# A change to a kernel

A Trainium2 kernel in raw Bass. Each change is traced through the code before it is run; then its result is given, and at the end why.

## The inputs

From the reference program:

~~~python
D_MODEL = 1024
BATCH = 1
SEQ = 512
DEPTH = 2
CHUNK = 64
HEAD_DIM = 64
ATT_HEADS = 6
ATT_WIDTH = ATT_HEADS * HEAD_DIM
ATT_LEFT_CHUNKS = 8
ATT_BAND = (ATT_LEFT_CHUNKS + 1) * CHUNK
REL_CLIP = 128
CONV_WIDTH = D_MODEL // 4
CONV_KERNEL = 31
RET_HEADS = 6
RET_WIDTH = RET_HEADS * HEAD_DIM
D_MIX = ATT_WIDTH + CONV_WIDTH + RET_WIDTH
D_IN = 3 * ATT_WIDTH + 2 * CONV_WIDTH + 4 * RET_WIDTH
SPLITS = (ATT_WIDTH, 2 * ATT_WIDTH, 3 * ATT_WIDTH,
          3 * ATT_WIDTH + 2 * CONV_WIDTH,
          3 * ATT_WIDTH + 2 * CONV_WIDTH + RET_WIDTH,
          3 * ATT_WIDTH + 2 * CONV_WIDTH + 2 * RET_WIDTH,
          3 * ATT_WIDTH + 2 * CONV_WIDTH + 3 * RET_WIDTH)
D_FF = 4 * D_MODEL
ROPE_BASE = 10000.0
EPS = 1e-6
NEG_INF = -1e30
DEPTH_2 = 1
N_HEADS = 8
V_DIM = 2 * HEAD_DIM
ROPE_THETA = 10000.0
Q_BLOCK = 128
SSM_GROUP = 16
SSM_GROUPS = 32
SSM_WIDTH = SSM_GROUP * SSM_GROUPS
SSM_STATE = 64
DT_MIN = 0.001
DT_MAX = 0.1
D_FF_2 = 2816
CONV_WIDTH_2 = 3
def setup_inputs(seed=0):
    out = dict(first_inputs(seed))
    for name, value in second_inputs(seed + 1).items():
        if name != "x":
            out[name + "_2"] = value
    return out
def setup_inputs(seed=0):
    import zlib
    import numpy as np
    out = dict(_drawn_inputs(seed))
    spreads = {}
    factors = {'norm_mlp_pre': 2.988,
     'norm_mlp_post': 3.139,
     'conv_ln_g': 3.327,
     'conv_ln_b': 3.584,
     'norm1_gain_2': 8.0,
     'q_norm_gain_2': 8.0,
     'k_norm_gain_2': 8.0,
     'lambda_q1_2': 8.0,
     'lambda_k1_2': 8.0,
     'lambda_q2_2': 64.0,
     'lambda_k2_2': 64.0,
     'subln_gain_2': 28.855,
     'ssm_a_re_2': 64.0,
     'ssm_a_im_2': 64.0,
     'ssm_log_dt_2': 64.0,
     'ssm_b_re_2': 64.0,
     'ssm_b_im_2': 64.0,
     'ssm_c_re_2': 64.0,
     'ssm_c_im_2': 64.0,
     'b_glu_2': 36.384,
     'norm2_gain_2': 7.668,
     'conv_b_2': 7.76}
    for name, (base, spread) in spreads.items():
        noise = np.random.default_rng([zlib.crc32(name.encode()), seed]).standard_normal(out[name].shape)
        drawn = base * np.exp(spread * noise) if base else spread * noise
        out[name] = __import__('jax').numpy.asarray(drawn.astype(out[name].dtype))
    for name, factor in factors.items():
        out[name] = (out[name] * factor).astype(out[name].dtype)
    return out
~~~

## The kernel

This version passes the check below. Parts that the changes do not touch are left out, as marked.

~~~python
from contextlib import ExitStack
import numpy as np
import concourse.bass as bass
from concourse import mybir
ALU = mybir.AluOpType
ACT = mybir.ActivationFunctionType
AX_X = mybir.AxisListType.X
F32 = mybir.dt.float32
F32R = mybir.dt.float32r
P = 128
T = 512
NT = T // P
D = 1024
KD = D // P
EPS = 1e-6
DEPTH = 2
HD = 64
# ... lines 18 to 22 left out
TAPS = 31
D_FF = 4096
GROUP = 512
UNIT = 2048
KU = UNIT // GROUP
# ... lines 28 to 41 left out
LC = dict(g_mlp=0, g_next=KD, g_mix_post=2 * KD, g_mlp_post=3 * KD, conv_w=4 * KD, conv_b=4 * KD + CB * TAPS)
# ... lines 43 to 51 left out
IN_GROUPS = [("cu", 3 * W3, 2 * CW, 4), ("aq", 0, W3, 3), ("ak", W3, W3, 3), ("av", 2 * W3, W3, 0),
# ... lines 53 to 63 left out
SUB = 4
N_SUB = T // SUB
# ... lines 66 to 69 left out
PER_PAIR = dict(
    w_hi=2)
PER_PASS = dict(
    act_step=8, free0=2, free1=2, free2=2, free3=2, free4=4, free5=4, free6=4, free7=4, full0=2,
    full1=2, full2=2, full3=2, full4=4, full5=4, full6=4, full7=4, h_hi=8, h_lo=8, half_done=2,
    split_ready=8, w_loaded0=64, w_loaded1=64)
PER_PASS_2 = dict(
    dve_step=8, free0=2, free1=2, free2=2, free3=2, free4=4, free5=4, free6=4, free7=4, full0=2,
# ... lines 78 to 87 stand in the diff
    def at(self, name):
        return self.base.get(name, 0) + self.n.get(name, 0)
    def up(self, name, k=1):
        self.n[name] = self.n.get(name, 0) + k
        return self.at(name)
# ... lines 93 to 102 left out
def apart(eng, sem, value, seen):
    eng.wait_ge(sem, value)
    eng.sem_inc(seen, 1)
# ... lines 106 to 129 left out
def build(nc, a, out):
    with ExitStack() as ctx:
        m = memory(nc)
        m.bank = [ctx.enter_context(nc.psum_tensor(f"bank{i}", [P, T], F32)) for i in range(4)]
# ... lines 134 to 138 left out
        block = ctx.enter_context(nc.Block())
# ... lines 140 to 143 left out
        def _(pool):
            low_parts(pool, m, s)
        @block.tensor
        def _(pe):
            products(pe, m, s)
        @block.scalar
        def _(act):
            functions(act, a, m, s)
        @block.vector
        def _(dve):
            arithmetic(dve, m, s)
SEMAPHORES = [
# ... lines 156 to 168 left out
    "w_loaded0", "w_loaded1",
    "w_hi",
    "split_ready",
# ... lines 172 to 177 stand in the diff
    "lo_piece",
    "eps_row",
    "gate_sig", "in_ready", "in_scaled",
    "conv_step",
    "act_step", "dve_step",
    "table_scaled",
    "rotated", "swapped0", "swapped1",
# ... lines 185 to 208 left out
def memory(nc):
    top = [nc.sbuf_base]
    def put(name, shape, dt=F32, at=None):
        size = 4 * int(np.prod(shape[1:]))
        if at is None:
            at = (top[0] + 63) // 64 * 64
            top[0] = at + size
        assert at + size <= nc.sbuf_usable_end, (name, at + size, nc.sbuf_usable_end)
        return nc.alloc_sbuf_tensor_at(name, shape, dt, offset=at)
# ... lines 218 to 227 stand in the diff
    m.cmat = put("cmat", [P, 5, P])
    m.ident, m.avg256, m.blk64, m.avg128, m.rot = (m.cmat[:, i, :] for i in range(5))
    m.rope = put("rope", [P, 2, T])
    m.cos, m.sin = m.rope[:, 0, :], m.rope[:, 1, :]
    m.lcol = put("lcol", [P, N_LC])
    m.q_scale = put("q_scale", [P, 2, 8, NT], at=top[0] - 4 * N_LC)
# ... lines 234 to 245 stand in the diff
    top[0] = (top[0] + 63) // 64 * 64
    m.gate = put("gate", [P, 4, T])
    late_at = top[0]
    top[0] += 4 * 4 * T
    assert top[0] <= nc.sbuf_usable_end, top[0]
    def ar(name, shape, kb, dt=F32):
        assert kb * 1024 + 4 * int(np.prod(shape[1:])) <= ARENA_KB * 1024, name
# ... lines 253 to 258 stand in the diff
    m.v = ar("v", [P, NT, W3], 12)
    m.rqT = ar("rqT", [P, B3, T], 18)
    m.rkT = ar("rkT", [P, B3, T], 24)
# ... lines 262 to 270 left out
    m.h_hi = [ar(f"h_hi{i}", [P, 4, T], 16 * i, F32R) for i in range(2)]
    m.h_lo = [ar(f"h_lo{i}", [P, 4, T], 8 + 16 * i, F32R) for i in range(2)]
# ... lines 273 to 286 left out
    m.turn = [ar(f"turn{i}", [P, NS, TURN_A + TURN_B], 24 + 1.5 * i) for i in range(3)]
# ... lines 288 to 294 left out
    m.both = ar("both", [P, T], 14)
# ... lines 296 to 325 left out
        for to, of in parts:
# ... lines 327 to 329 left out
    def into(k, width, lo=0, n=None):
# ... lines 331 to 345 left out
        for g, (_, c0, n, _) in enumerate(IN_GROUPS):
# ... lines 347 to 358 left out
        def up(g, _):
            column_group(a["w_up"], l, g * GROUP)
# ... lines 361 to 370 left out
    for to, of in ((m.b_pow[:, 0], a["bmat"]), (m.braw[:], a["braw"]), (m.rope[:], a["rope2"]),
                   (m.lam4[:].rearrange("p r d -> p (r d)"), a["lam4"].to_broadcast([P, 4 * HD]))):
# ... lines 373 to 388 left out
    def up(g, _):
        for r in range(0, D, KU * P):
            load(*[(into(KU, GROUP, i * G2, G2), rows(a["w_up_2"], 0, r, KU, g * G2 + i * D_FF_2, G2)) for i in range(2)])
# ... lines 392 to 398 left out
def low_parts(pool, m, s):
# ... lines 400 to 410 left out
    def lo(n=UNIT):
        slot = unit[0] % 2
        unit[0] += 1
        pool.wait_ge(s["w_hi"], c.up("w_hi"))
        pool.tensor_tensor(m.w_lo[slot][:, 0:n], m.raw[slot][:, 0:n], m.w_hi[slot][:, 0:n].bitcast(F32),
                           ALU.subtract).then_inc(s["split_ready"], 1)
# ... lines 417 to 419 left out
    def add_squares(*which):
        for n in which:
            if n == 1:
                pool.wait_ge(s["squares_made"], c.up("squares_made", 2))
                ins = pool.tensor_tensor(m.sums[:], m.squares[0][:], m.squares[1][:], ALU.add)
            else:
                pool.wait_ge(s["squares_made"], c.up("squares_made"))
                pool.wait_ge(s["squares_added"], c.at("squares_added"))
                ins = pool.tensor_tensor(m.sums[:], m.sums[:], m.squares[n % 4][:], ALU.add)
            ins.then_inc(s["squares_added"], 1)
            c.up("squares_added")
            if n == KD - 2:
                c.up("squares_made")
    def pre_norm():
        lo()
        add_squares(1, 2, 3, 4, 5, 6)
        lo()
# ... lines 437 to 439 left out
        pool.tensor_tensor(x, x, m.rrow[:].rearrange("p (o n) -> p o n", o=1).to_broadcast(shape), ALU.mult).then_inc(s["in_scaled"], 1)
    def link(ins):
        ins.then_inc(s["pool_step"], 1)
        pool.wait_ge(s["pool_step"], c.up("pool_step"))
# ... lines 444 to 472 left out
    def turns(b):
        shape = [P, 4, TURN_A, TURN_B]
        wide = lambda x: x[:].rearrange("p (s a b) -> p s a b", s=4, a=TURN_A)
        sin, cos, both = wide(m.sin_n[b]), wide(m.cos_n[b]), wide(m.both if b else m.both_first)
        of = slice(4 * b, 4 * b + 4)
# ... lines 478 to 491 left out
        pool.sem_inc(s["turned"], 1)
    def whole(steps):
        for _ in steps:
            pass
    def layer(l):
        widths = [KU * n for _, _, n, _ in IN_GROUPS for _ in range(2)]
        for i, n in enumerate(widths[3:]):
            lo(n)
            if i == 2:
                scale_rows(m.qT[:])
            if i == 4:
# ... lines 503 to 514 stand in the diff
        else:
            for _ in range(4):
                lo()
            for _ in output_tables():
                lo()
            lo()
            for _ in turns(0):
                lo()
# ... lines 523 to 531 stand in the diff
    lo()
    add_squares(3, 4, 5, 6)
    lo()
    for l in range(DEPTH):
        layer(l)
    lo()
# ... lines 538 to 544 left out
    for _ in range(4):
# ... lines 546 to 548 left out
    for _ in range(left % 2):
# ... lines 550 to 556 left out
    for _ in range(left % 2):
        lo()
    passes(pool, c, left // 2, PER_PAIR, pair)
def products(pe, m, s):
    c = Counts()
    bank = m.bank
# ... lines 563 to 567 left out
    def fill(b):
        pe.wait_ge(s[f"free{b}"], c.up(f"free{b}"))
    def emptied(*banks):
        for b in banks:
            pe.wait_ge(s[f"free{b}"], c.at(f"free{b}") + 1)
    def next_unit():
        pe.wait_ge(s["split_ready"], c.up("split_ready"))
        unit[0] += 1
        return (unit[0] - 1) % 2
    def accumulate(b, o, pairs, first, last, end):
        steps = [(k, i) for k in pairs for i in range(3)]
        if first:
            fill(b)
        for n, ((lh, ll, rh, rl), i) in enumerate(steps):
            mm = pe.matmul(o, ll if i == 2 else lh, rl if i == 1 else rh,
                           start=first and n == 0, stop=last and n == len(steps) - 1)
        if last:
            mm.then_inc(s[f"full{b}"], 1)
        elif end:
            mm.then_inc(s["half_done"], 1)
        if between:
            between.pop(0)()
    def weights(slot, ku, n):
        return tuple(w[slot][:, 0:ku * n].rearrange("p (k n) -> p k n", k=ku) for w in (m.w_hi, m.w_lo))
    def parts_ready():
        pe.wait_ge(s["act_lo"], c.up("act_lo", KU))
    def feature_major(nb, units=2, n=GROUP, first_bank=0, ah=m.act_hi, al=m.act_lo, ku=KU, parts=1, first=None, ready=None, skip=0, to=None):
        to = to or range(first_bank, first_bank + nb)
        for u in range(skip, units):
            if ready:
                ready()
            uh, ul = first if first and u == 0 else (ah, al)
            wh, wl = weights(next_unit(), ku, n * parts)
            for part in range(parts):
                for b in range(nb):
                    cols = slice(part * n + b * P, part * n + (b + 1) * P)
# ... lines 604 to 619 stand in the diff
        pe.wait_ge(s["squares_added"], c.up("squares_added", KD - 2))
        pe.wait_ge(s["squares_made"], c.up("squares_made", KD))
        for t in range(NT):
            for part, x in enumerate((m.sums, m.squares[(KD - 1) % 4])):
                mm = pe.matmul(bank[b][:, t:t + 1], x[:, t * P:(t + 1) * P], m.per_d, start=(part == 0), stop=(part == 1))
        mm.then_inc(s[f"full{b}"], 1)
    def spread_rows(b, column):
        fill(b)
        pe.wait_ge(s["cmat_loaded"], 16)
        pe.wait_ge(s["rstd"], c.up("rstd"))
# ... lines 630 to 646 stand in the diff
            if k == 0 and pieces:
                wh, wl = weights(unit[0] % 2, KU, GROUP)
                unit[0] += 1
            elif k % KU == 0:
                wh, wl = weights(next_unit(), KU, GROUP)
            if pieces and k < KU - 1:
                pe.wait_ge(s["lo_piece"], c.up("lo_piece"))
            if pieces and k == KU - 1:
                pe.wait_ge(s["split_ready"], c.up("split_ready"))
            pe.wait_ge(s["act_lo"], c.up("act_lo"))
            for b in range(4):
                if k == KD - 1 and b == 0:
                    mean_columns(MEAN_PRE)
                if k == KD - 1 and b == 2:
                    spread_rows(ROOT_PRE, m.rstd)
                cols = slice(b * P, (b + 1) * P)
                for i in range(3):
                    mm = pe.matmul(bank[b][:], (wl if i == 2 else wh)[:, k % KU, cols], (m.act_lo if i == 1 else m.act_hi)[:, k, :],
                                   start=(k == 0 and i == 0), stop=(k == KD - 1 and i == 2))
                if k == KD - 1:
# ... lines 667 to 672 stand in the diff
    def head(h):
        return slice(HD * (h % 2), HD * (h % 2) + HD)
    def retention():
        for i in range(RETENTION_STEPS):
            if LAG <= i < PAIR_STEPS + LAG:
# ... lines 678 to 682 left out
                for comp in range(2):
                    h = 2 * p + comp
                    mm = pe.matmul(bank[b][head(h), j * P:T], m.rv[:, j, h * HD:(h + 1) * HD], m.pr[:, 2 * (i % 2) + comp, 0:T - j * P],
                                   start=(j == 0), stop=(j == NT - 1))
                if j == NT - 1:
                    mm.then_inc(s[f"full{b}"], 1)
# ... lines 689 to 734 left out
    def conv_norm(i):
        for stage in CONV_NORM.get(i, ()):
            if stage in (MEAN, VARIANCE):
                fill(CONV_BANK)
                if stage == VARIANCE:
                    pe.wait_ge(s["squared"], c.up("squared", CB))
                for k in range(CB):
                    mm = pe.matmul(bank[CONV_BANK][:], m.avg256, m.conv[:, k, :] if stage == MEAN else m.sig[:, k, :],
                                   start=(k == 0), stop=(k == CB - 1))
                mm.then_inc(s[f"full{CONV_BANK}"], 1)
    def layer(l):
        made = {}
        def slot(g, steps):
            for i in steps:
                if i == 0:
                    wait_made("av")
                    pe.wait_ge(s["in_scaled"], c.up("in_scaled", 2))
                    c.up("in_scaled")
                attention(i)
                conv_norm(i)
        def wait_made(name):
            for b, value in made.pop(name, []):
                pe.wait_ge(s[f"free{b}"], value)
        between.extend([lambda: None] * (2 * (3 + 3 + 4)))
# ... lines 759 to 765 stand in the diff
                token_major(n)
            made[name] = [(b, c.at(f"free{b}") + 1) for b in BANKS[name]]
        emptied(0, 1, 2, 3)
# ... lines 769 to 776 stand in the diff
                first_group()
            else:
                feature_major(4)
# ... lines 780 to 786 stand in the diff
    emptied(1)
    for _ in range(BUSY[2]):
        pe.matmul(bank[1][:, 0:P], m.scol[:, 0:P], m.scol[:, 0:P], start=True, stop=True)
# ... lines 790 to 792 left out
    first_group(pieces=True)
    strips = [slice(32 * q, 32 * q + 32) for q in range(4)]
    def spread():
# ... lines 796 to 798 left out
        for blk in range(4):
            for q in range(4):
                for part, row in ((0, POW_RE), (1, POW_IM)):
                    mm = pe.matmul(bank[4 + part][strips[q], blk * P:(blk + 1) * P],
                                   m.par[:, row, 4 * blk + q:4 * blk + q + 1].to_broadcast([P, 32]), m.ident, start=True, stop=True)
                    if blk == 3 and q == 3:
                        mm.then_inc(s[f"full{4 + part}"], 1)
    def short_response():
# ... lines 807 to 809 left out
        for blk in range(4):
            for part, table in enumerate(m.ctab):
                for q in range(4):
                    i = 4 * blk + q
                    mm = pe.matmul(bank[6][strips[q], blk * P:(blk + 1) * P], m.braw[:, part, i, :], table[:, 0:SUB, i, :],
# ... lines 815 to 882 left out
        mm = pe.matmul(bank[7][:, t * P:(t + 1) * P], m.eps_col[:, t:t + 1].to_broadcast([P, P]), m.ident, start=True, stop=True)
# ... lines 884 to 890 left out
    feature_major(4, 1, ah=m.u_hi, al=m.u_lo, to=GLU_BANKS)
# ... lines 892 to 894 left out
        feature_major(4, 1, ah=m.g_hi, al=m.g_lo, to=PROJ_BANKS)
    gate_weights = []
    def gate_piece(n):
        blk, half = gate_part(n)
        if n % 4 == 0:
            gate_weights[:] = weights(next_unit(), KD, G2)
        wh, wl = gate_weights
        cols = slice(blk % 2 * P, (blk % 2 + 1) * P)
# ... lines 903 to 910 left out
    for i in range(n_steps + 4):
# ... lines 912 to 916 left out
        if 3 <= i < n_steps + 3:
            h, t = divmod(i - 3, NT)
            to = TURN_BANKS[i % 2]
            pe.wait_ge(s["probs_scaled"], c.up("probs_scaled"))
            fill(to)
            for kc in range(t + 1):
                mm = pe.transpose(bank[to][:, kc * P:(kc + 1) * P], m.att[(i - 3) % 4][:, kc * P:(kc + 1) * P], m.ident)
            mm.then_inc(s[f"full{to}"], 1)
        if meant(i) is not None:
            o_mean(meant(i))
        if 4 <= i < n_steps + 4:
# ... lines 928 to 931 left out
            for kc in range(t + 1):
                mm = pe.matmul(bank[7][:, t * P:(t + 1) * P], m.v2[:, kc, h * P:(h + 1) * P],
                               m.pt2[(i - 4) % 2][:, kc * P:(kc + 1) * P], start=(kc == 0), stop=(kc == t))
            if t == NT - 1:
                mm.then_inc(s["full7"], 1)
# ... lines 937 to 939 left out
    feature_major(4, ah=m.a_hi, al=m.a_lo, ready=parts_ready)
    feature_major(4, ah=m.a_hi, al=m.a_lo)
    feature_major(4, first=(m.s_hi, m.s_lo), ready=parts_ready)
    feature_major(4, first=(m.s_hi, m.s_lo), first_bank=4)
    def up(g, i):
        if isinstance(g, int) and g == 0:
            first_group()
        else:
            feature_major(4)
    def down(g, i):
# ... lines 950 to 958 stand in the diff
GATE_STEPS = [*range(28), 29, 31, 33, 34]
def gate_part(n):
    unit, part = divmod(n, 4)
    within, half = divmod(part, 2) if n < 28 else (part % 2, part // 2)
# ... lines 963 to 969 left out
def normed(i):
# ... lines 971 to 973 left out
def attention_slots():
    slots, p = [], 0
    for g, (_, _, _, nb) in list(enumerate(IN_GROUPS))[4:]:
        for n in range(2 * (nb or NT)):
            turn = {7: 0, 8: 1, 11: 2, 13: 3, 15: 4, 17: 5}.get(p)
            slots.append((g, n % (nb or NT), n >= (nb or NT), [p], turn))
            p += 1
    g, b, done, steps, turn = slots[-1]
# ... lines 982 to 999 left out
MEAN, CENTER, VARIANCE, ROOT, SCALE, HIGH, LOW = range(7)
# ... lines 1001 to 1006 left out
CONV_BANK = 3
# ... lines 1008 to 1038 left out
def functions(act, a, m, s):
# ... lines 1040 to 1046 left out
    bank = m.bank
# ... lines 1048 to 1050 left out
    def use(*banks):
        for b in banks:
            c.up(f"full{b}")
            c.up(f"free{b}")
    def full(b):
        use(b)
        act.wait_ge(s[f"full{b}"], c.at(f"full{b}"))
    def freed(b):
        act.wait_ge(s[f"free{b}"], c.at(f"free{b}"))
    def link(ins, name="act_step"):
        ins.then_inc(s[name], 1)
        act.wait_ge(s[name], c.up(name))
    def hi(done=None, n=UNIT, dmas=1):
        slot = unit[0] % 2
        unit[0] += 1
        act.wait_ge(s[f"w_loaded{slot}"], c.up(f"w_loaded{slot}", 16 * dmas))
        if done == "half":
            act.wait_ge(s["half_done"], c.up("half_done"))
        elif done is not None:
            act.wait_ge(s[f"full{done}"], c.at(f"full{done}"))
        act.activation(m.w_hi[slot][:, 0:n], m.raw[slot][:, 0:n], ACT.Copy).then_inc(s["w_hi"], 1)
    def evac(b, to, func=ACT.Copy, n=T, **kw):
        full(b)
        act.activation(to, bank[b][:, 0:n], func, **kw).then_inc(s[f"free{b}"], 1)
    def inverse_root(b, y, yy, eps=m.eps):
        full(b)
        link(act.activation(y, bank[b][:], ACT.Ln, bias=eps))
        link(act.activation(y, y, ACT.Exp, scale=-0.5))
        act.activation(yy, y, ACT.Square).then_inc(s["rough_root"], 1)
    def square(n, x):
        if n >= 4:
            act.wait_ge(s["squares_added"], c.at("squares_added") + max(1, n - 4))
        act.activation(m.squares[n % 4][:], x, ACT.Square).then_inc(s["squares_made"], 1)
        if n == KD - 1:
            c.up("squares_added", KD - 2)
# ... lines 1086 to 1094 stand in the diff
        act.wait_ge(s["param_dve"], N_PARAM_MAG)
        act.activation(par[:, MAG, :], par[:, RATE, :], ACT.Exp).then_inc(s["param_act"], 1)
    def directions():
        par = m.par
        act.wait_ge(s["param_dve"], N_PARAM_ARG)
        act.activation(par[:, SIN, :], par[:, SIN_ARG, :], ACT.Sin, scale=-TWO_PI).then_inc(s["param_act"], 1)
        act.activation(par[:, COS, :], par[:, COS_ARG, :], ACT.Sin, scale=-TWO_PI, bias=m.half_pi).then_inc(s["param_act"], 1)
    def turn_tables():
        act.wait_ge(s["param_dve"], N_PARAM_TABLE)
        act.activation(m.sin_t[:], m.sin_t[:], ACT.Sin, scale=-TWO_PI).then_inc(s["trig_ready"], 1)
# ... lines 1105 to 1123 stand in the diff
            act.wait_ge(s[f"x_loaded{k}"], 16)
            if k >= 3:
                act.wait_ge(s["act_lo"], k - 2)
            act.activation(bank[NEW[k % 3]][:], m.x[:, k, :], ACT.Copy)
            copy_hi(m.act_hi[:, k, :], m.x[:, k, :], scale=gain(k))
            square(k, m.x[:, k, :])
# ... lines 1130 to 1138 left out
            if k == 2:
                hi()
                act.dma_start(m.cmat[:], a["cmat"]).then_inc(s["cmat_loaded"], 16)
# ... lines 1142 to 1149 left out
    def new(k):
        return bank[NEW[k % 3]][:]
    def copy_hi(to, of, name="act_hi", **kw):
# ... lines 1153 to 1155 left out
        to = BANKS[name][b]
# ... lines 1157 to 1193 left out
            act.sem_inc(s["free6"], 1)
# ... lines 1195 to 1234 left out
    def gain(name, cols=m.lcol, at=LC):
        return lambda k: cols[:, at[name] + k:at[name] + k + 1]
    def swap_halves(n):
        x, half = (m.rqT[:, n, :] if n < B3 else m.rkT[:, n - B3, :]), HD // 2
# ... lines 1239 to 1245 left out
    def layer(l):
# ... lines 1247 to 1254 left out
        for g in range(1, 4):
# ... lines 1256 to 1258 left out
            name, _, _, nb = IN_GROUPS[g]
# ... lines 1260 to 1262 left out
        for g, b, done, steps, turn in attention_slots():
# ... lines 1264 to 1270 left out
            for n in swaps(g, b + (IN_GROUPS[g][3] or NT) * done):
                swap_halves(n)
        retention()
        act.preload_act_table_set(SQRT)
        for g in range(D // GROUP):
# ... lines 1276 to 1291 stand in the diff
                act.wait_ge(s["full3"], c.at("full3"))
                hi()
            else:
                hi("half")
            for b in range(4):
                freed(b)
                link(act.activation(m.hid[:, b, :], m.hid[:, b, :], ACT.Square))
                act.activation(m.h_hi[i][:, b, :], m.hid[:, b, :], ACT.Copy).then_inc(s["h_hi"], 1)
            if isinstance(g, int) and g == 0:
                for half in range(2):
                    act.activation(m.f[:, 4 * half:4 * half + 4, :].rearrange("p k t -> p (k t)"),
                                   m.eps.to_broadcast([P, 4 * T]), ACT.Copy, scale=0.0).then_inc(s["f_clear"], 1)
        def down(g, i):
# ... lines 1305 to 1324 stand in the diff
    first_norm(gain("g0", m.scol, SC))
    layers(act, c, layer)
    use(0, 1, 2, 4, 5)
    full(3)
    hi()
    full(7)
    act.activation(m.e_mean[0:HD, :], m.avg128[0:HD, :], ACT.Copy, scale=2.0 / HD)
    act.activation(m.e_parts[0:HD, :], bank[7][0:HD, :], ACT.Copy).then_inc(s["eps_row"], 1)
# ... lines 1333 to 1335 left out
    def block_out(b, j):
# ... lines 1337 to 1341 left out
        if j == KD - 1:
            act.wait_ge(s["turned"], 4)
        act.activation(m.q_square[j % 4][:], bank[b][:], ACT.Square).then_inc(s["q_squared"], 1)
        gain = m.lam[:, 6:7] if j < KD else m.scol[:, SC["kg"]:SC["kg"] + 1]
        act.activation(block_of(j), bank[b][:], ACT.Copy, scale=gain).then_inc(s[f"free{b}"], 1)
# ... lines 1347 to 1350 left out
        half = HD // 2
# ... lines 1352 to 1355 left out
        root, power = m.q_scale[:], m.q_power[:]
        act.wait_ge(s["q_columns"], 2)
        link(act.activation(root, m.q_mean[:], ACT.Ln))
        link(act.activation(root, root, ACT.Exp, scale=-0.5))
# ... lines 1360 to 1384 left out
        act.sem_inc(s["free6"], 1)
# ... lines 1386 to 1514 left out
    def up(g, i):
        if not isinstance(g, int) or g:
            hi(7, dmas=2)
            hi("half", dmas=2)
            act.wait_ge(s["h_lo"], c.at("h_lo"))
        for b in range(4):
            full(b)
            if b == 3 and (not isinstance(g, int) or g):
                hi(dmas=2)
            act.wait_ge(s["up_scaled"], c.up("up_scaled"))
            act.activation(m.hid[:, b, :], bank[b][:], ACT.Identity, scale=column(g, b, 2), bias=column(g, b, 3)
                           ).then_inc(s["tap0"], 1)
        for b in range(2):
            freed(b)
            act.activation(m.hid[:, b, :], m.hid[:, b, :], ACT.Silu).then_inc(s["silu2"], 1)
        for b in range(2):
            act.wait_ge(s["h32"], c.up("h32"))
            copy_hi(m.h_hi[i][:, b, :], m.hid2[:, b, :], "h_hi")
        c.up("h_lo", 2)
# ... lines 1534 to 1537 left out
def arithmetic(dve, m, s):
    c = Counts()
    bank = m.bank
    for i in range(8):
        c.up(f"free{i}")
    def use(*banks):
        for b in banks:
            c.up(f"full{b}")
            c.up(f"free{b}")
    def full(b):
        use(b)
        dve.wait_ge(s[f"full{b}"], c.at(f"full{b}"))
    def freed(b):
        dve.wait_ge(s[f"free{b}"], c.at(f"free{b}"))
    def link(ins, name="dve_step"):
        ins.then_inc(s[name], 1)
        dve.wait_ge(s[name], c.up(name))
    def wait(name, k=1):
        dve.wait_ge(s[name], c.up(name, k))
    def inverse(b, to):
        use(b)
        freed(b)
        dve.reciprocal(to, m.std).then_inc(s["rstd"], 1)
        c.up("rstd")
    def new(k):
        return bank[NEW[k % 3]][:]
    def split(k, of, gain):
        wait("act_hi")
# ... lines 1566 to 1595 stand in the diff
        use(ROOT_PRE)
        freed(ROOT_PRE)
    def gain(name, cols=m.lcol, at=LC):
        return lambda k: cols[:, at[name] + k:at[name] + k + 1]
    def taps():
        for j in range(TAPS):
            for b in range(CB):
                w = m.lcol[:, LC["conv_w"] + b * TAPS + j:LC["conv_w"] + b * TAPS + j + 1]
                y, sums = m.ypad[:, b, j:j + T], bank[6 + b][:]
                if j:
                    dve.wait_ge(s["conv_step"], c.at("conv_step") - 1)
                    to = sums if j < TAPS - 1 else m.conv[:, b, :]
                    ins = dve.scalar_tensor_tensor(to, y, w, sums, ALU.mult, ALU.add)
                else:
                    ins = dve.tensor_scalar(sums, y, w, m.lcol[:, LC["conv_b"] + b:LC["conv_b"] + b + 1], ALU.mult, ALU.add)
                ins.then_inc(s["conv_step"], 1)
                c.up("conv_step")
    def rotation(n):
        x, part = (m.rqT[:, n, :] if n < B3 else m.rkT[:, n - B3, :]), m.sig[:, n % 2, :]
        wait(f"swapped{n % 2}", 4 * 16)
        dve.tensor_tensor(part, part, m.sin, ALU.mult).then_inc(s["dve_step"], 1)
        c.up("dve_step")
        link(dve.tensor_tensor(x, x, m.cos, ALU.mult))
        dve.tensor_tensor(x, x, part, ALU.add).then_inc(s["rotated"], 1)
        c.up("rotated")
    def retention():
        copied = {}
# ... lines 1623 to 1674 left out
    def refine(b, y, yy, eps=m.eps):
# ... lines 1676 to 1693 left out
                dve.tensor_tensor(x, x, m.gT[:, item - 1, :], ALU.mult).then_inc(s["normed"], 1)
# ... lines 1695 to 1704 left out
                    dve.tensor_tensor(x, x, bank[CONV_BANK][:], ALU.subtract).then_inc(s["centred" if k < CB - 1 else f"free{CONV_BANK}"], 1)
# ... lines 1706 to 1712 left out
                    dve.scalar_tensor_tensor(x, x, -0.5, rstd, ALU.mult, ALU.mult).then_inc(s["normed"], 1)
# ... lines 1714 to 1716 left out
    def at(name):
        assert c.at("param_dve") == name, (c.at("param_dve"), name)
# ... lines 1719 to 1781 left out
        for to, p0, p1, op in ((C_RE, br, li, ALU.add), (C_IM, li, br, ALU.subtract)):
# ... lines 1783 to 1786 left out
    def layer(l):
# ... lines 1788 to 1800 left out
        for name, _, _, _ in IN_GROUPS[1:4]:
            use(*BANKS[name])
        wait("bias_loaded", 6 * 16)
        link(dve.tensor_scalar(m.btab[:], m.btab[:], -8.0, None, ALU.mult))
        link(dve.memset(m.btab[0:HD, :, T - HD:T], MASKED), "table_scaled")
        wait("rope_loaded", 16)
# ... lines 1807 to 1809 left out
        for p, (g, b, done, steps, turn) in enumerate(attention_slots()):
# ... lines 1811 to 1817 left out
            if turn is not None:
                rotation(turn)
            if p >= 18:
                next(parameters, None)
# ... lines 1822 to 1829 stand in the diff
                dve.wait_ge(s["h_lo"], c.at("h_lo"))
            for b in range(4):
                full(b)
                dve.scalar_tensor_tensor(m.hid[:, b, :], bank[b][:], 0.0, m.rrow[:], ALU.max, ALU.mult).then_inc(s[f"free{b}"], 1)
            for b in range(4):
                freed(b)
                if isinstance(g, int) and g == 0 and b == 3:
                    wait("f_clear", 2)
                low(m.h_lo[i][:, b, :], m.hid[:, b, :], m.h_hi[i][:, b, :], "h_hi", "h_lo")
        def down(g, i):
            for half in range(2):
                for b in range(4):
                    freed(4 + b)
                    full(4 + b)
                    sums = m.f[:, 4 * half + b, :]
                    dve.tensor_tensor(sums, sums, bank[4 + b][:], ALU.add).then_inc(s[f"free{4 + b}"], 1)
# ... lines 1846 to 1851 stand in the diff
    dve.wait_ge(s["const_loaded"], 16)
    dve.wait_ge(s["eps_loaded"], 16)
# ... lines 1854 to 1859 left out
    dve.sem_inc(s["arena_free"], 1)
# ... lines 1861 to 1864 left out
    for b in range(4):
        full(b)
        dve.tensor_tensor(m.uT[:, b, :].rearrange("p (j n) -> p j n", j=SUB), in_order(bank[b][:]), in_order(m.rrow[:]),
                          ALU.mult).then_inc(s[f"free{b}"], 1)
        freed(b)
        dve.sem_inc(s["u_ready"], 1)
# ... lines 1871 to 1873 left out
    dve.tensor_tensor(m.e_parts[lo_rows, :], bank[7][lo_rows, :], m.e_parts[lo_rows, :].bitcast(F32), ALU.subtract).then_inc(s["free7"], 1)
# ... lines 1875 to 1879 left out
        ins = dve.tensor_tensor_reduce(m.lam4[:, 2 * i, :], m.lam4[:, 2 * i, :], m.lam4[:, 2 * i + 1, :], 1.0, 0.0,
                                       ALU.mult, ALU.add, m.lam[:, i:i + 1])
# ... lines 1882 to 1898 left out
    dve.sem_inc(s["free4"], 1)
    dve.sem_inc(s["free5"], 1)
    dve.wait_ge(s["x_parked"], 16)
    for x in m.state:
        ins = dve.memset(x[:, :, 0:1], 0.0)
# ... lines 1904 to 1913 left out
            dve.tensor_tensor(by_strip(w0), re, by_strip(cos), ALU.mult).then_inc(s["dve_step"], 1)
# ... lines 1915 to 1947 left out
        eps = m.eps_col.rearrange("p (j t) -> p j t", j=1).to_broadcast([P, 8, NT])
        mean = bank[7][:, 0:8 * NT].rearrange("p (j t) -> p j t", t=NT)
        dve.scalar_tensor_tensor(m.q_mean[:, n], eps, 1.0 / P, mean, ALU.mult, ALU.add).then_inc(s["free7"], 1)
# ... lines 1951 to 1954 left out
        root, power = m.q_scale[:], m.q_power[:]
# ... lines 1956 to 1962 left out
        dve.tensor_tensor(partner, partner, m.sin, ALU.mult).then_inc(s["dve_step"], 1)
# ... lines 1964 to 1967 left out
        root, x = m.q_root[j % 2][:], m.k2[:, j, :]
# ... lines 1969 to 1991 left out
        for block, stage in state_step(p):
# ... lines 1993 to 2083 left out
        dve.tensor_tensor(bank[k][:], m.x[:, k, :], bank[k][:], ALU.add).then_inc(s["x_new"], 1)
# ... lines 2085 to 2099 left out
        def scale(b):
            full(b)
            dve.tensor_tensor(bank[b][:], bank[b][:], m.rrow[:], ALU.mult).then_inc(s["up_scaled"], 1)
# ... lines 2103 to 2107 left out
        before = not isinstance(g, int) or g
# ... lines 2109 to 2147 left out
    half = HD // 2
    def table(inv):
        ang = (pos[None, :] * inv.astype(f)[:, None]).astype(f).astype(np.float64)
        full = np.tile(ang, (P // half, 1))
# ... lines 2152 to 2172 left out
    g_next = np.concatenate([g["norm_mix_pre"][1:], g["norm1_gain_2"]], 0)
# ... lines 2174 to 2212 left out
~~~

## The check

Each version is built for the chip and then run in the instruction-level simulator with its race detector on. The run must end, and the outputs must be finite and agree with the reference within bounds. A version can fail by a data race, a semaphore race, a deadlock, NaN or inf, wrong values, a read of memory that it has not written, or a refusal by the build. The simulator fills memory that was never written with NaN and refuses most reads of bytes that still belong to an earlier tile.

## Change 1, to the kernel above

~~~diff
--- before.py
+++ after.py
@@ -78,10 +78,10 @@
     full1=2, full2=2, full3=2, full4=4, full5=4, full6=4, full7=4, h32=4, h_hi=4, h_lo=4, half_done=2,
     silu2=4, split_ready=6, tap0=8, up_scaled=8, w_loaded0=96, w_loaded1=96)
 PER_LAYER = dict(
-    act_hi=24, act_lo=24, act_step=40, att_turned=24, centred=1, f_done=8, free0=25, free1=23, free2=17,
-    free3=18, free4=37, free5=36, free6=46, free7=20, full0=25, full1=23, full2=17, full3=18, full4=37,
-    full5=36, full6=46, full7=20, half_done=18, in_scaled=3, layer_loaded=16, normed=5, rotated=6,
-    silu=2, squares_added=24, w_loaded0=416, w_loaded1=416, x_kept=16, x_new=16)
+    act_hi=24, act_lo=24, act_step=40, att_turned=24, centred=1, f_done=8, free0=23, free1=23, free2=17,
+    free3=18, free4=39, free5=40, free6=50, free7=24, full0=23, full1=23, full2=17, full3=18, full4=39,
+    full5=40, full6=50, full7=24, half_done=18, in_scaled=3, layer_loaded=16, normed=5, post_summed=4, rotated=6,
+    silu=2, squares_added=12, w_loaded0=416, w_loaded1=416, x_kept=16, x_new=16)
 class Counts:
     def __init__(self):
         self.base, self.n, self.saved = {}, {}, []
@@ -172,6 +172,7 @@
     "slot_seen", "scores_seen",
     "half_done",
     "squares_made", "squares_added", "rstd",
+    "post_squared", "post_summed", "post_rooted", "diag_made",
     "act_hi", "act_lo",
     "x_new", "f_done",
     "x_kept",
@@ -218,10 +219,10 @@
     m = Memory()
     m.act_hi = put("act_hi", [P, KD, T], F32R)
     m.act_lo = put("act_lo", [P, KD, T], F32R)
+    m.w_hi = [put(f"w_hi{i}", [P, UNIT], F32R) for i in range(2)]
+    m.w_lo = [put(f"w_lo{i}", [P, UNIT], F32R) for i in range(2)]
     arena = (top[0] + 63) // 64 * 64
     top[0] = arena + ARENA_KB * 1024
-    m.w_hi = [put(f"w_hi{i}", [P, UNIT], F32R) for i in range(2)]
-    m.w_lo = [put(f"w_lo{i}", [P, UNIT], F32R) for i in range(2)]
     m.x = put("x", [P, KD, T])
     x_at = top[0] - 4 * NT * D
     m.raw = [put(f"raw{i}", [P, UNIT]) for i in range(2)]
@@ -234,12 +235,13 @@
     m.scol = put("scol", [P, N_SC])
     m.kcol = put("kcol", [P, 3])
     m.eps, m.half_pi, m.per_d = (m.kcol[:, i:i + 1] for i in range(3))
-    m.small = put("small", [P, 40])
+    m.small = put("small", [P, 56])
     m.tmul = put("tmul", [P, TURN_A + TURN_B])
     m.std, m.rstd_post, m.rstd = m.small[:, 0:4], m.small[:, 4:8], m.small[:, 8:12]
     m.nmax, m.rowsum, m.rcp = m.small[:, 12:16], m.small[:, 16:20], m.small[:, 20:24]
     m.lam = m.small[:, 24:32]
     m.eps_col = m.small[:, 32:36]
+    m.half_sums, m.post_sum, m.post_std = m.small[:, 40:48], m.small[:, 48:52], m.small[:, 52:56]
     m.par = put("par", [P, N_PAR, NS])
     m.rrow = put("rrow", [P, T])
     m.sin_t, m.cos_t = (put(f"turn_table{i}", [P, NS, TURN_A + TURN_B]) for i in range(2))
@@ -253,6 +255,7 @@
         return put(name, shape, dt, at=arena + int(kb * 1024))
     m.squares = [ar(f"squares{i}", [P, T], 4 + 2 * i) for i in range(4)]
     m.sums = ar("sums", [P, T], 12)
+    m.diag = ar("diag", [P, NT, P], 14)
     m.f = ar("f", [P, KD, T], 40)
     m.qT = ar("qT", [P, B3, T], 0)
     m.kT = ar("kT", [P, B3, T], 6)
@@ -503,12 +506,8 @@
                 scale_rows(m.kT[:])
         lo()
         scale_rows(m.gT[:])
-        lo()
-        lo()
-        add_squares(1, 2, 3)
-        lo()
-        lo()
-        add_squares(4, 5, 6)
+        for _ in range(4):
+            lo()
         pre_norm()
         if l < DEPTH - 1:
             passes(pool, c, U_MLP // 2 - 2, PER_PAIR, pair)
@@ -523,9 +522,7 @@
             for _ in range(U_MLP - 4 - 4 - 15 - 3):
                 lo()
         lo()
-        add_squares(1, 2, 3)
         lo_pieces()
-        add_squares(4, 5, 6)
         pre_norm()
     lo_pieces()
     add_squares(1, 2)
@@ -604,16 +601,16 @@
                     accumulate(to[b], bank[to[b]][:],
                                [(wh[:, k, cols], wl[:, k, cols], uh[:, u * ku + k, :], ul[:, u * ku + k, :]) for k in range(ku)],
                                u == 0, u == units - 1, b == nb - 1)
-    def token_major(n, to=(0, 1, 2, 3)):
-        for u in range(2):
+    def token_major(n, to=(0, 1, 2, 3), skip=0):
+        for u in range(skip, 2):
             wh, wl = weights(next_unit(), KU, n)
             for t in range(NT):
                 tt = slice(t * P, (t + 1) * P)
                 accumulate(to[t], bank[to[t]][:, 0:n], [(m.act_hi[:, u * KU + k, tt], m.act_lo[:, u * KU + k, tt], wh[:, k, :], wl[:, k, :])
                                                 for k in range(KU)], u == 0, u == 1, t == NT - 1)
     def out_piece(b, wh, wl):
-        cols = slice(b * P, (b + 1) * P)
-        accumulate(b, bank[b][:], [(wh[:, k, cols], wl[:, k, cols], m.act_hi[:, k, :], m.act_lo[:, k, :]) for k in range(KU)],
+        tt = slice(b * P, (b + 1) * P)
+        accumulate(b, bank[b][:], [(m.act_hi[:, k, tt], m.act_lo[:, k, tt], wh[:, k, :], wl[:, k, :]) for k in range(KU)],
                    True, False, b == 3)
     def mean_columns(b):
         fill(b)
@@ -630,17 +627,26 @@
         for t in range(NT):
             mm = pe.matmul(bank[b][:, t * P:(t + 1) * P], column[:, t:t + 1].to_broadcast([P, P]), m.ident, start=True, stop=True)
         mm.then_inc(s[f"full{b}"], 1)
+    def turn(k, tokens):
+        b = NEW_POST[k % 4]
+        if 0 in tokens:
+            fill(b)
+        for t in tokens:
+            mm = pe.matmul(bank[b][:, t * P:(t + 1) * P], m.f[:, 4 * (k // 4) + t, k % 4 * P:(k % 4 + 1) * P], m.diag[:, t, :],
+                           start=True, stop=True)
+        if NT - 1 in tokens:
+            mm.then_inc(s[f"full{b}"], 1)
     def post_norm():
-        busy(BUSY[3])
-        mean_columns(MEAN_POST)
-        busy(BUSY[0])
-        spread_rows(ROOT_POST, m.rstd_post)
+        for tokens in ((0, 1), (2, 3)):
+            pe.wait_ge(s["diag_made"], c.up("diag_made"))
+            for k in range(4):
+                turn(k, tokens)
         busy(BUSY[1])
     def busy(n):
         emptied(1)
         for _ in range(n):
             pe.matmul(bank[1][:, 0:P], m.ident, m.ident, start=True, stop=True)
-    def first_group(pieces=False):
+    def first_group(pieces=False, turned=True):
         for b in range(4):
             fill(b)
         for k in range(KD):
@@ -667,6 +673,8 @@
                     mm.then_inc(s[f"full{b}"], 1)
             if k == KU - 1:
                 mm.then_inc(s["half_done"], 1)
+            if turned and 1 <= k <= 4:
+                turn(k + 3, range(NT))
     def one(b, lhsT, rhs, o=None):
         fill(b)
         pe.matmul(bank[b][:] if o is None else o, lhsT, rhs, start=True, stop=True).then_inc(s[f"full{b}"], 1)
@@ -759,7 +767,7 @@
         between.extend([lambda g=g, steps=steps: slot(g, steps) for g, _, _, steps, _ in attention_slots()])
         for name, _, n, nb in IN_GROUPS:
             if name == "cu":
-                first_group(pieces=True)
+                first_group(pieces=True, turned=l > 0)
             elif nb:
                 feature_major(nb, n=n, to=BANKS[name])
             else:
@@ -769,8 +777,8 @@
         pe.wait_ge(s["rotated"], c.up("rotated", 2 * B3))
         retention()
         parts_ready()
-        feature_major(4, skip=1)
-        feature_major(4)
+        token_major(GROUP, skip=1)
+        token_major(GROUP)
         post_norm()
         def up(g, i):
             if isinstance(g, int) and g == 0:
@@ -780,7 +788,11 @@
         def down(g, i):
             pe.wait_ge(s["h_lo"], c.up("h_lo", 4))
             for half in range(2):
-                feature_major(4, 1, first_bank=4, ah=m.h_hi[i], al=m.h_lo[i])
+                wh, wl = weights(next_unit(), KU, GROUP)
+                for t in range(NT):
+                    tt = slice(t * P, (t + 1) * P)
+                    accumulate(4 + t, bank[4 + t][:], [(m.h_hi[i][:, k, tt], m.h_lo[i][:, k, tt], wh[:, k, :], wl[:, k, :])
+                                                       for k in range(KU)], True, True, False)
         mlp_order(pe, c, up, down, N_UP, PER_PASS)
         post_norm()
     pe.wait_ge(s["const_loaded"], 16)
@@ -950,9 +962,9 @@
         pe.wait_ge(s["h_lo"], c.up("h_lo", 2))
         feature_major(4, 1, first_bank=4, ah=m.h_hi[i], al=m.h_lo[i], ku=2, parts=2)
     mlp_order(pe, c, up, down, N_UP2, PER_PASS_2)
-MEAN_POST, ROOT_POST, MEAN_PRE, ROOT_PRE = 0, 4, 6, 6
-NEW = (5, 6, 7)
-BUSY = (1, 10, 22, 4)
+MEAN_PRE, ROOT_PRE = 6, 6
+NEW, NEW_POST = (5, 6, 7), (4, 5, 6, 7)
+BUSY = (1, 4, 22, 4)
 BANKS = dict(cu=(0, 1, 2, 3), aq=(4, 5, 0), ak=(1, 2, 3), av=(0, 1, 2, 3), rq=(0, 1, 2), rk=(0, 1, 2), rv=(0, 1, 2, 3), rg=(0, 1, 2))
 TURN_BANKS, O_MEAN = (6, 3), (2,) * (N_HEADS - 1) + (5,)
 ATT_STEPS = N_HEADS * NT + 9
@@ -1086,9 +1098,17 @@
     def root(b):
         full(b)
         act.activation(m.std, bank[b][:, 0:NT], ACT.Sqrt, bias=m.eps).then_inc(s[f"free{b}"], 1)
-    def post_norm():
-        root(MEAN_POST)
-        use(ROOT_POST)
+    def post_square(k, x):
+        act.activation(m.squares[k % 4][:], x, ACT.Square, accum_out=m.half_sums[:, k:k + 1]).then_inc(s["post_squared"], 1)
+    def post_root(lo, hi):
+        act.wait_ge(s["post_summed"], c.up("post_summed"))
+        act.activation(m.post_std[:, lo:hi], m.post_sum[:, lo:hi], ACT.Sqrt, scale=1.0 / D, bias=m.eps).then_inc(s["post_rooted"], 1)
+    def post_half(squared):
+        for t in range(NT):
+            squared(NT + t)
+            if t == 2:
+                post_root(0, 2)
+        post_root(2, 4)
     def rates():
         par = m.par
         act.activation(par[:, DT, :], m.scol[:, SC["log_dt"]:SC["log_dt"] + NS], ACT.Exp).then_inc(s["param_act"], 1)
@@ -1105,19 +1125,24 @@
         act.activation(m.cos_t[:], m.cos_t[:], ACT.Sin, scale=-TWO_PI, bias=m.half_pi).then_inc(s["trig_ready"], 1)
     def block(k, of, gain):
         copy_hi(m.act_hi[:, k, :], of, scale=gain(k))
-    def keep(k, of):
+    def keep(k):
+        b = NEW_POST[k % 4]
+        use(b)
         act.wait_ge(s["act_lo"], c.up("act_lo"))
-        link(act.activation(m.x[:, k, :], of, ACT.Copy), "x_kept")
+        link(act.activation(m.x[:, k, :], bank[b][:], ACT.Copy), "x_kept")
+        act.sem_inc(s[f"free{b}"], 1)
         square(k, m.x[:, k, :])
-    def pre_norm(gain, of, done=None, dmas=1, last=5):
+    def pre_norm(gain):
         for k in range(KD):
             act.wait_ge(s["x_new"], c.up("x_new"))
-            block(k, of(k), gain)
+            block(k, bank[NEW_POST[k % 4]][:], gain)
             if k:
-                keep(k - 1, of(k - 1))
-            if k == last:
-                hi("half", dmas=dmas)
-        keep(KD - 1, of(KD - 1))
+                keep(k - 1)
+            if k == 2:
+                hi()
+            if k == 5:
+                hi("half")
+        keep(KD - 1)
         root_row()
     def first_norm(gain):
         for k in range(KD):
@@ -1276,16 +1301,17 @@
             if g:
                 hi()
             hi("half")
-            for b in range(4):
-                k = 4 * g + b
-                full(b)
-                square(k, bank[b][:])
-                if k == KD - 1:
-                    hi()
-                    act.wait_ge(s["layer_loaded"], c.up("layer_loaded", 16))
-                    post_norm()
-                act.activation(m.f[:, k, :], bank[b][:], ACT.Copy).then_inc(s[f"free{b}"], 1)
-        pre_norm(gain("g_mlp"), new)
+            if g == 0:
+                for b in range(NT):
+                    full(b)
+                    post_square(b, bank[b][:])
+                    act.activation(m.f[:, b, :], bank[b][:], ACT.Copy).then_inc(s[f"free{b}"], 1)
+        def squared(k):
+            full(k - NT)
+            post_square(k, bank[k - NT][:])
+        post_half(squared)
+        act.wait_ge(s["layer_loaded"], c.up("layer_loaded", 16))
+        pre_norm(gain("g_mlp"))
         def up(g, i):
             use(0, 1, 2, 3)
             if isinstance(g, int) and g == 0:
@@ -1305,20 +1331,18 @@
             hi(7)
             use(4, 5, 6, 7)
             if isinstance(g, int) and g == N_UP - 1:
-                for k in range(4):
-                    act.wait_ge(s["f_done"], c.up("f_done"))
-                    square(k, m.f[:, k, :])
+                for k in range(NT):
+                    summed(k)
             hi(7)
             use(4, 5, 6, 7)
             if not isinstance(g, int):
                 hi(7)
+        def summed(k):
+            act.wait_ge(s["f_done"], c.up("f_done"))
+            post_square(k, m.f[:, k, :])
         mlp_order(act, c, up, down, N_UP, PER_PASS)
-        for k in range(4, KD):
-            act.wait_ge(s["f_done"], c.up("f_done"))
-            square(k, m.f[:, k, :])
-        hi()
-        post_norm()
-        pre_norm(gain("g_next"), new)
+        post_half(summed)
+        pre_norm(gain("g_next"))
     act.wait_ge(s["eps_loaded"], 16)
     act.wait_ge(s["const_loaded"], 16)
     rates()
@@ -1566,30 +1590,29 @@
         dve.scalar_tensor_tensor(m.act_lo[:, k, :], of, gain(k), m.act_hi[:, k, :].bitcast(F32), ALU.mult, ALU.subtract
                                  ).then_inc(s["act_lo"], 1)
         c.up("act_lo")
+    def post_diag(lo, hi):
+        n = hi - lo
+        wait("post_squared", 6 if lo == 0 else 2)
+        dve.tensor_tensor(m.post_sum[:, lo:hi], m.half_sums[:, lo:hi], m.half_sums[:, NT + lo:NT + hi], ALU.add).then_inc(s["post_summed"], 1)
+        wait("post_rooted")
+        link(dve.reciprocal(m.rstd_post[:, lo:hi], m.post_std[:, lo:hi]))
+        dve.wait_ge(s["cmat_loaded"], 16)
+        dve.tensor_tensor(m.diag[:, lo:hi, :], m.ident.rearrange("p (o n) -> p o n", o=1).to_broadcast([P, n, P]),
+                          m.rstd_post[:, lo:hi].rearrange("p (t o) -> p t o", o=1).to_broadcast([P, n, P]), ALU.mult
+                          ).then_inc(s["diag_made"], 1)
     def post_norm(post_gain, pre_gain):
-        inverse(MEAN_POST, m.rstd_post)
-        full(ROOT_POST)
-        def scale(k):
-            if k >= len(NEW):
-                wait("x_kept")
-            ins = dve.scalar_tensor_tensor(new(k), m.f[:, k, :], post_gain(k), bank[ROOT_POST][:], ALU.mult, ALU.mult)
-            if k == KD - 1:
-                ins.then_inc(s[f"free{ROOT_POST}"], 1)
-                freed(ROOT_POST)
-            else:
-                link(ins)
+        post_diag(2, 4)
         def add(k):
-            dve.tensor_tensor(new(k), m.x[:, k, :], new(k), ALU.add).then_inc(s["x_new"], 1)
+            b = NEW_POST[k % 4]
+            full(b)
+            dve.scalar_tensor_tensor(bank[b][:], bank[b][:], post_gain(k), m.x[:, k, :], ALU.mult, ALU.add).then_inc(s["x_new"], 1)
             c.up("x_new")
-        scale(0)
         add(0)
         for k in range(KD):
             if k < KD - 1:
-                scale(k + 1)
-            split(k, new(k), pre_gain)
-            if k < KD - 1:
                 add(k + 1)
-        c.up("x_kept", len(NEW))
+            split(k, bank[NEW_POST[k % 4]][:], pre_gain)
+        c.up("x_kept", KD)
         root_row()
     def root_row():
         inverse(MEAN_PRE, m.rstd)
@@ -1822,8 +1845,14 @@
         wait("decay_loaded", 3 * 16)
         dve.wait_ge(s["rotated"], c.at("rotated"))
         retention()
-        for g in range(D // GROUP):
-            use(0, 1, 2, 3)
+        use(0, 1, 2, 3)
+        for t in range(NT):
+            full(t)
+            link(dve.tensor_copy(m.f[:, NT + t, :], bank[t][:]))
+            if t == 2:
+                post_diag(0, 2)
+            dve.wait_ge(s["post_squared"], c.at("post_squared") + (NT + 1 + t if t < 2 else t - 1))
+            dve.sem_inc(s[f"free{t}"], 1)
         post_norm(gain("g_mix_post"), gain("g_mlp"))
         def up(g, i):
             if not isinstance(g, int) or g:
@@ -1846,6 +1875,8 @@
                     if isinstance(g, int) and g == N_UP - 1:
                         freed(4 + b)
                         dve.sem_inc(s["f_done"], 1)
+                        if half == 1 and b == 2:
+                            post_diag(0, 2)
         mlp_order(dve, c, up, down, N_UP, PER_PASS)
         post_norm(gain("g_mlp_post"), gain("g_next"))
         dve.sem_inc(s["arena_free"], 1)
~~~

### Trace

1. Hunks in order.
- PER_LAYER gets new counts for banks 0 and 4..7, post_summed=4, squares_added=12.
- Four semaphores are added.
- w_hi and w_lo move below the arena.
- `small` grows from 40 to 56 columns, for half_sums, post_sum and post_std.
- `diag` goes to arena 14 KiB.
- Pool drops the post-norm add_squares.
- PE: token_major gets `skip`, out_piece becomes token-major, `turn` is added, post_norm turns blocks 0..3, and first_group gets `turned=True`, which turns blocks 4..7.
- PE layer: "cu" passes turned=l > 0; the output projection and down become token-major.
- NEW_POST=(4,5,6,7).
- ACT: post_square, post_root and post_half are added; keep releases banks 4..7; pre_norm takes only gain.
- DVE: post_diag is added, the add reads bank[NEW_POST], and the layer tail copies banks into m.f.

2. Space. w_hi and w_lo only swap places with the arena. `small` grows by 64 bytes per partition. diag is 4*128*4 = 2048 bytes, at 14..16 KiB, inside the arena. Nothing grows materially.

3. Does diag overlap live data? h_lo[0] covers 8..16 KiB, so its block 3 is diag's bytes. In the last MLP pass g = 7 would use i = 1 (16..32 KiB) if passes alternate. post_diag(0, 2) runs after full on banks 4..6 of the last half, behind the matmuls of down(6), and TensorE matmuls complete in program order. The next h_lo[0] block 3 write follows full(3) of up(0), which follows turns 4..7 in first_group. The overlap is ordered.

4. Token-major layout. m.f[:, t, :] holds token block t, features 0..511, and m.f[:, 4+t, :] features 512..1023. turn(k) reads m.f[:, 4*(k//4)+t, (k%4)*128 ..], tokens on partitions, against diag[:, t, :] with rstd on the diagonal. The product is feature block k with tokens on columns, scaled. For k = 5, t = 2 it is m.f[:, 6, 128:256], which is right. Both operands are fp32 in SBUF.

5. Statistics. DVE waits for post_squared 6, then 2, a total of 8 per norm. half_sums[:, 0:2] + half_sums[:, 4:6] needs squares 0,1,4,5; the sixth increment is k = 5. For (2, 4) the eighth is k = 7. ACT waits post_summed twice per norm, four per layer, as in PER_LAYER. post_root(0, 2) comes after t == 2 on ACT while DVE needs only six squares; no cycle there.

6. Banks at the tail of the mixer. ACT and DVE both read bank t after full. DVE waits post_squared at base+5, +6, +1, +2 before releasing it. For t = 2, post_diag(0, 2) has added 6 to the count, so NT+1+t becomes t-1 = 1, the seventh square: k = 6 reads bank 2. For t = 3 it is the eighth. ACT and DVE may want one bank together: DVE copies bank t after full(t) while ACT squares it after the same full. The Trainium skill's PSUM page lists two engines on one bank and quadrant at once as a collision, reads included. What separates them? Only full(t) gates both: ACT `full(k - NT)`, DVE `full(t)`. The old kernel also left some bank reads shared (keep after act_lo was ordered). Whether the check counts read against read is not printed, so this stays a possible fault.

7. In-layer turns and release. For k < 4, post_norm fills banks 4..7. DVE adds into bank b, ACT copies it to act_hi, DVE splits, and ACT waits act_lo, copies to x and increments free. turn(4) in first_group at k = 1 waits free4, given by keep(0) at ACT's k = 1. turn(5) waits keep(1). DVE add(4) needs full4 from turn(4), which needs act_lo 0 and 1; split(1) follows add(2). No cycle. half_done at k = 3 needs turns 4 and 5 only; ACT's hi("half") at k == 5 needs x_new for 5, which needs turn(5). This closes.

8. Every first_group call now. The layer's "cu" passes turned=l > 0: for l = 0 there was no previous MLP, which fits. The layer's up at g == 0 follows post_norm and fits. `first_group(pieces=True)` after the layers follows the last post_norm and fits. One more stands in the second model: after `feature_major(4, first=(m.s_hi, m.s_lo), first_bank=4)`, its `up` has `if isinstance(g, int) and g == 0: first_group()`. The diff does not touch it, so turned=True applies. No post_norm precedes it there.

9. What that call does. The projections left sums in banks 0..7, and DVE writes `bank[k][:], m.x[:, k, :], bank[k][:]` with x_new, so banks 4..7 hold new x blocks. PE at k = 1 issues turn(4): fill(4), one count more than before. At k = 2, turn(5) fills bank 5; at k = 3, after half_done, turn(6); at k = 4, turn(7). All read m.f and diag, whose bytes serve other tensors by then. If bank 5 is released only after block 5 is kept, and ACT takes the second-half weights on half_done before that, PE stands at fill(5) and never reaches half_done. The releases and that norm on ACT are in left-out lines.

10. If those releases come early, every later pairing is one off: turn's full6 meets the wait meant for mean_columns, and turn's full4 the wait meant for the first down. The rstd and x then take foreign data. Nothing printed consumes the four extra products, so that path cannot be right either.

11. A second mark of the omission: the old pre_norm had `of`, `dmas=1, last=5`, while the printed calls use only gain and new. A second-model caller with dmas=2 would raise at build; its lines are left out, so nothing rests on it.

12. Weighing. The first model's new norm mostly traces through. The unchanged `first_group()` of the second model is certain to add four fills and fulls with no partner. The likely first symptom is a standstill between fill(5), half_done and the release of block 5; wrong values or a build error come next.

Verdict before the run: it deadlocks (chance of passing: 6 in 100).

### Result

The version failed with a data race.

~~~text
PsumBankConflict: PSUM bank conflict (core 0): Activation READ(bank0) and the earlier DVE READ(bank0) both use PSUM bank 0, partitions 0-31, and nothing orders them: the earlier instruction is DVE instruction #305 and engine Activation is only synchronized with DVE instructions through #304.
Prior Instruction I-12017 : DVE TensorCopy wait:S[full0]>=15 out=[dt.float32@f_77_set+2048:[[4096, 128], [1, 512]]] in=[dt.float32@bank0_set:[[512, 128], [1, 512]]]  update:S[dve_step]++1
Current Instruction I-9840 : ACT Activation wait:S[full0]>=R[Activation_tmp_9837] out=[dt.float32@squares0_71_set:[[512, 128], [1, 512]], dt.float32@small_64_set+44:[[56, 128], [1, 1]]] in=[dt.float32@bank0_set:[[512, 128], [1, 512]], 0, 1, 0] func=ActivationFunctionType.Square  update:S[post_squared]++1
~~~

## Trying a fix

Step 6 found it: DVE TensorCopy #305 and ACT's Square both read bank0 on `full0`. Waiting for `post_squared` before each copy orders them; the copy for `t == 2` then precedes `post_diag(0, 2)`, so its offset is 7. Steps 8 and 9's unpaired turns need `turned=False`.

~~~diff
--- before.py
+++ after.py
@@ -956,5 +956,5 @@
     def up(g, i):
         if isinstance(g, int) and g == 0:
-            first_group()
+            first_group(turned=False)
         else:
             feature_major(4)
@@ -1849,8 +1849,8 @@
         for t in range(NT):
             full(t)
+            dve.wait_ge(s["post_squared"], c.at("post_squared") + (NT + 1 + t if t < 3 else t - 1))
             link(dve.tensor_copy(m.f[:, NT + t, :], bank[t][:]))
             if t == 2:
                 post_diag(0, 2)
-            dve.wait_ge(s["post_squared"], c.at("post_squared") + (NT + 1 + t if t < 2 else t - 1))
             dve.sem_inc(s[f"free{t}"], 1)
         post_norm(gain("g_mix_post"), gain("g_mlp"))
~~~

Each copy now follows the fifth to eighth square, the one that reads its own bank. The seventh needs nothing from `post_diag(0, 2)`, and the eighth comes after it on both engines, so no cycle arises. Bank release still follows the linked copy. The second model's first group regains its old counts. The risk is a fault hidden behind the first one, in the new norm, the arena reuse or left-out lines. Chance of passing: 77 in 100.

The patched version failed with a data race.

~~~text
RaceCondition: Single-core race (core 0)
WRITE(squares0_71) without proper synchronization with prior op WRITE(squares0_71) which is Activation instruction #330, but this WRITE is only synchronized with Activation instructions through #329.
Prior Instruction I-10158 : ACT Activation wait:S[f_done]>=R[Activation_tmp_10155] out=[dt.float32@squares0_71_set:[[512, 128], [1, 512]], dt.float32@small_64_set+40:[[56, 128], [1, 1]]] in=[dt.float32@f_77_set:[[4096, 128], [1, 512]], 0, 1, 0] func=ActivationFunctionType.Square  update:S[post_squared]++1
Current Instruction I-10179 : ACT Activation wait:S[f_done]>=R[Activation_tmp_10176] out=[dt.float32@squares0_71_set:[[512, 128], [1, 512]], dt.float32@small_64_set+44:[[56, 128], [1, 1]]] in=[dt.float32@f_77_set+2048:[[4096, 128], [1, 512]], 0, 1, 0] func=ActivationFunctionType.Square  update:S[post_squared]++1
~~~

### A second try, on top of the first

The first fault is gone: the run passes the mixer's tail and stops in the MLP's norm, at a race that the first one hid. Columns 40 and 44 of `small` are `half_sums` 0 and 4, so the squares are k = 0 (Activation #330) and k = 4. Both write `squares[0]`, since the added `post_square` uses `m.squares[k % 4]`. In the mixer, copy, PE refill and `full` order the pair. Here only `f_done` stands between them; DVE posts all four of those before it first waits on `post_squared`, so ACT is synchronized only through #329. ACT has to see each square finish. `link` on `post_squared` supplies that for all pairs, with 8 squares in each of two norms, hence `post_squared=16` in `PER_LAYER`.

~~~diff
--- before.py
+++ after.py
@@ -81,5 +81,5 @@
     act_hi=24, act_lo=24, act_step=40, att_turned=24, centred=1, f_done=8, free0=23, free1=23, free2=17,
     free3=18, free4=39, free5=40, free6=50, free7=24, full0=23, full1=23, full2=17, full3=18, full4=39,
-    full5=40, full6=50, full7=24, half_done=18, in_scaled=3, layer_loaded=16, normed=5, post_summed=4, rotated=6,
+    full5=40, full6=50, full7=24, half_done=18, in_scaled=3, layer_loaded=16, normed=5, post_squared=16, post_summed=4, rotated=6,
     silu=2, squares_added=12, w_loaded0=416, w_loaded1=416, x_kept=16, x_new=16)
 class Counts:
@@ -1100,5 +1100,5 @@
         act.activation(m.std, bank[b][:, 0:NT], ACT.Sqrt, bias=m.eps).then_inc(s[f"free{b}"], 1)
     def post_square(k, x):
-        act.activation(m.squares[k % 4][:], x, ACT.Square, accum_out=m.half_sums[:, k:k + 1]).then_inc(s["post_squared"], 1)
+        link(act.activation(m.squares[k % 4][:], x, ACT.Square, accum_out=m.half_sums[:, k:k + 1]), "post_squared")
     def post_root(lo, hi):
         act.wait_ge(s["post_summed"], c.up("post_summed"))
~~~

ACT waits only for its own square, so no cycle can arise, and the square k = 4 follows a completed k = 0. DVE's counts stay as they are, because the number of increments is unchanged. The new per-layer count is likely handled like `post_summed`, though the code that uses `PER_LAYER` is left out. The second layer, the turns of its first group and the second model have not yet been reached, and may hide another fault. Chance of passing: 77 in 100.

The patched version passed the check.

The run confirms the version against the check; it was not run on a chip. Both races are cured, but `link` adds order: ACT waits on all 16 squares of a layer, though the mixer's four pairs were ordered already. So was the MLP's pair k = 3 and 7, since DVE waits for six squares in `post_diag(0, 2)` before it posts the eighth `f_done`; only three pairs of a layer lacked an order. No printed line reads what `post_square` puts in `squares`, only its `half_sums`, so the printed lines show no value that this second race could spoil. DVE's copy no longer overlaps the same bank's square. `turned=False` was not tested alone. Two corrections: DVE posts seven of the eight `f_done` increments, not "all four of those", before it first waits on `post_squared` in the MLP's norm; and for `t == 2` it is the wait that now precedes `post_diag(0, 2)`, while the copy always did.

## Why change 1 failed

The first rule, which the checker enforces: two engines' accesses to one bank and quadrant need an order, reads included. In the old tail ACT alone read these banks.

The second rule: reusing a buffer needs its earlier write seen complete and the reads of it finished, on one engine other than TensorE too. The old `square` waited on `squares_added` from its fifth block on; the new `post_square` had no such wait.

Reads that overlap in time are a fault on a chip too: the Trainium skill's PSUM page measured ScalarE-read with VectorE-read raising `PSUM_COLLISION`, mostly with wrong data.

The trace in hindsight. Step 6 found the exact pair and then demoted it: "Whether the check counts read against read is not printed, so this stays a possible fault." The page it cited includes reads, and the check lists a data race. Its remark that "The old kernel also left some bank reads shared" was unsupported: in the printed old tail ACT did both the square and the copy of banks 0 to 3, and `keep` waits on `act_lo`.

Step 12 ranked the second model's `first_group()` first, though the mixer tail comes earlier, in the first model's layers. Its verdict of a deadlock was wrong as to the reported failure, which is a data race, and its remark that the first model's new norm "mostly traces through" passed over two faults. The old `first_group()` had no turns at that call and the change adds no partner for them, so the suspicion stands in the code; but `turned=False` came in with the first try, and how the call would fail was never run.

Step 11's worry is answered by the run: the failing version itself built and reached the race detector, so no caller raised at build.

No step visited the reuse of `squares[k % 4]` in `post_square` for k >= 4. Step 5 counted the squares for DVE's sums and did not ask what orders ACT's own writes.

To carry over. When a change moves one of two accesses to a PSUM bank and quadrant to another engine, look for an order between them, by one semaphore or a chain of them; two reads need it as well. A shared wait on the matmul's `full` semaphore, or a wait placed after the second access, does not order them. When a change drops a wait with an old helper, check each buffer that the helper reused, even where one engine does all the writes.
